# A change to a kernel

A Trainium2 kernel in Tile. Each change is traced through the code before it is run; then its result is given, and at the end why.

## The inputs

From the reference program:

~~~python
D_MODEL = 1024
BATCH = 1
SEQ = 2048
DEPTH = 1
HEAD_DIM = 64
RWKV_HEADS = 8
RWKV_WIDTH = RWKV_HEADS * HEAD_DIM
DECAY_LORA = 32
AAA_LORA = 32
ATTN_HEADS = 8
ATTN_WIDTH = ATTN_HEADS * HEAD_DIM
MIX_WIDTH = RWKV_WIDTH + ATTN_WIDTH
Q_RANK = 256
KV_RANK = 128
IDX_HEADS = 4
IDX_DIM = 64
TOPK_MAX = 256
Q_BLOCK = 128
NORM_EPS = 1e-6
LN_EPS = 1e-5
GN_EPS = 64e-5
SHIFT_SIZES = [RWKV_WIDTH, RWKV_WIDTH, RWKV_WIDTH, DECAY_LORA, AAA_LORA]
SHIFT_COLS = sum(SHIFT_SIZES)
IN_SIZES = [SHIFT_COLS, RWKV_WIDTH, Q_RANK, KV_RANK, IDX_DIM, IDX_HEADS, ATTN_WIDTH]
IN_COLS = sum(IN_SIZES)
SHIFT_SPLITS = np.cumsum(SHIFT_SIZES)[:-1].tolist()
IN_SPLITS = np.cumsum(IN_SIZES)[:-1].tolist()
kernel_name = "hymba_rwkv7_dsa_hybrid"
_drawn_inputs = setup_inputs
def setup_inputs(seed: int = 0) -> dict:
    key = jax.random.key(seed)
    ks = jax.random.split(key, 24)
    L = DEPTH
    f32 = jnp.float32
    nrm = lambda k, shape, scale: scale * jax.random.normal(k, shape, f32)
    gain = lambda k, shape: 1.0 + 0.05 * jax.random.normal(k, shape, f32)
    hd = (L, RWKV_HEADS, HEAD_DIM)
    return {
        "x": nrm(ks[0], (BATCH, SEQ, D_MODEL), 1.0),
        "norm_g": gain(ks[1], (L, D_MODEL)),
        "w_in": nrm(ks[2], (L, D_MODEL, IN_COLS), D_MODEL ** -0.5),
        "mu_shift": jax.random.uniform(ks[3], (L, SHIFT_COLS), f32),
        "w0": jax.random.uniform(ks[4], (L, RWKV_WIDTH), f32, -2.0, 2.0),
        "w_up": nrm(ks[5], (L, DECAY_LORA, RWKV_WIDTH), 0.5 * DECAY_LORA ** -0.5),
        "a0": nrm(ks[6], (L, RWKV_WIDTH), 0.5),
        "a_up": nrm(ks[7], (L, AAA_LORA, RWKV_WIDTH), 0.5 * AAA_LORA ** -0.5),
        "k_k": 0.85 + 0.05 * jax.random.normal(ks[8], hd, f32),
        "k_a": gain(ks[9], hd),
        "r_k": nrm(ks[10], hd, 0.1),
        "gn_g": gain(ks[11], hd),
        "gn_b": nrm(ks[12], hd, 0.02),
        "q_norm_g": gain(ks[13], (L, Q_RANK)),
        "kv_norm_g": gain(ks[14], (L, KV_RANK)),
        "w_uq": nrm(ks[15], (L, Q_RANK, ATTN_WIDTH), Q_RANK ** -0.5),
        "w_uk": nrm(ks[16], (L, ATTN_HEADS, KV_RANK, HEAD_DIM), KV_RANK ** -0.5),
        "w_uv": nrm(ks[17], (L, ATTN_HEADS, KV_RANK, HEAD_DIM), KV_RANK ** -0.5),
        "w_qidx": nrm(ks[18], (L, Q_RANK, IDX_HEADS * IDX_DIM), Q_RANK ** -0.5),
        "kidx_g": gain(ks[19], (L, IDX_DIM)),
        "kidx_b": nrm(ks[20], (L, IDX_DIM), 0.02),
        "w_out": nrm(ks[21], (L, MIX_WIDTH, D_MODEL), MIX_WIDTH ** -0.5),
        "final_g": gain(ks[22], (D_MODEL,)),
    }
def setup_inputs(seed=0):
    import zlib
    import numpy as np
    out = dict(_drawn_inputs(seed))
    spreads = {}
    factors = {'k_k': 200.0,
     'gn_g': 9.408,
     'gn_b': 24.479,
     'q_norm_g': 6.994,
     'kv_norm_g': 8.0,
     'kidx_g': 7.665,
     'kidx_b': 8.0,
     'w_up': 2.828,
     'k_a': 2.845,
     'r_k': 2.78}
    for name, (base, spread) in spreads.items():
        noise = np.random.default_rng([zlib.crc32(name.encode()), seed]).standard_normal(out[name].shape)
        drawn = base * np.exp(spread * noise) if base else spread * noise
        out[name] = __import__('jax').numpy.asarray(drawn.astype(out[name].dtype))
    for name, factor in factors.items():
        out[name] = (out[name] * factor).astype(out[name].dtype)
    return out
~~~

## The kernel

This version passes the check below. Parts that the changes do not touch are left out, as marked.

~~~python
from contextlib import ExitStack, contextmanager
import concourse.bass as bass
import concourse.tile as tile
from concourse import mybir
from concourse._compat import with_exitstack
F32 = mybir.dt.float32
F32R = mybir.dt.float32r
BF16 = mybir.dt.bfloat16
I32 = mybir.dt.int32
U16 = mybir.dt.uint16
F16 = mybir.dt.float16
AF = mybir.ActivationFunctionType
OP = mybir.AluOpType
AX = mybir.AxisListType
PSUM = bass.MemoryType.PSUM
T = 2048
D = 1024
NB = 16
NG = 4
KD = 8
HD = 64
NP = 4
TOPK = 256.0
BIG = 2.0 ** 100
STEPS = 12
LOW = -3.0e38
DEC = 0.6065306597126334
C_R, C_K, C_V, C_WD, C_GR, C_QD, C_KV, C_KI, C_WI, C_GA = (
    0, 512, 1024, 1536, 1600, 2112, 2368, 2496, 2560, 2564)
@with_exitstack
def kernel_body(ctx: ExitStack, tc: tile.TileContext, x, norm_g, w_in, mu_shift, w0, w_up, a0, a_up,
# ... lines 32 to 34 left out
    V, S, G, PE = nc.vector, nc.scalar, nc.gpsimd, nc.tensor
    dma = nc.sync.dma_start
    uid = [0]
    def nm(s):
        uid[0] += 1
        return f"{s}_{uid[0]}"
    consts = ctx.enter_context(tc.tile_pool(name="consts", bufs=1))
    def const(shape, dt, name):
        return consts.tile(shape, dt, name=name, tag=name)
    def dram(shape, dt, name):
        return tc.dram_tile(shape, dt, name=name)
# ... lines 46 to 56 left out
    def on_act(b):
        return b % 2 == 0
    ident = const([128, 128], F32, "ident")
    V.memset(ident, 1.0)
    G.affine_select(ident, ident, pattern=[[1, 128]], base=0, channel_multiplier=-1,
                    compare_op=OP.is_equal, fill=0.0)
# ... lines 63 to 72 left out
    def colvec(ap, n, name):
        t = const([128, n], F32, name)
        dma(t, ap.rearrange("(n p) -> p n", p=128))
        return t
# ... lines 77 to 102 left out
    def rpow(out_ap, in_ap):
        G.tensor_tensor(out_ap, in_ap, mhalf[:in_ap.shape[0], :in_ap.shape[-1]], op=OP.pow)
    def f32(ap):
        return ap.bitcast(F32)
    @contextmanager
    def later():
        old = tc.cur_priority
        tc.cur_priority = old + 1000000
        yield
        tc.cur_priority = old
    def pools(stack, name, side):
        return (stack.enter_context(tc.tile_pool(name=name, bufs=1, side=side, reuse_waits="tile")),
                stack.enter_context(tc.tile_pool(name=name + "p", bufs=1, side=side, space=PSUM, reuse_waits="tile")))
# ... lines 116 to 133 left out
    with tc.tile_pool(name="pB", bufs=1) as pb, tc.tile_pool(name="pBp", bufs=1, space=PSUM) as pbp:
        any_bad = pb.tile([128, 1], F32, name="any_bad", tag="any_bad")
        V.tensor_reduce(any_bad, bad, axis=AX.X, op=OP.max)
        rows = pbp.tile([1, 1], F32, name="rows", tag="rows")
        PE.matmul(rows, any_bad, ones1, start=True, stop=True)
        flag = pb.tile([1, 1], I32, name="flag", tag="flag")
        V.tensor_scalar(flag, rows, 0.5, None, op0=OP.is_gt)
# ... lines 141 to 143 left out
    if dbg:
        for n in dbg:
            v = locals().get(n)
            for i, t in enumerate(v if isinstance(v, list) else [v]):
# ... lines 148 to 151 left out
                o = nc.dram_tensor(f"dbg_{n}_{i}", list(t.shape), t.dtype, kind="ExternalOutput").ap()
                dma(o, t)
class NS:
    def __init__(self, d):
        self.__dict__.update(d)
def picker(e, tls, KI, wi_a, wi_s, fast):
    tc, dma, V, S, G, PE, f32, nm = e.tc, e.dma, e.V, e.S, e.G, e.PE, e.f32, e.nm
# ... lines 159 to 170 left out
        G.affine_select(cmask, cmask, pattern=[[-1, 128]], base=0, channel_multiplier=1,
                        compare_op=OP.is_ge, fill=LOW)
# ... lines 173 to 178 left out
    def queries(j):
# ... lines 180 to 186 left out
        for hp in range(2):
            pq = e.pss.tile([128, 2, 256], F32, name=nm("lg"), tag="lg", bufs=2)
# ... lines 189 to 199 left out
    def scores(b, qh, ql):
# ... lines 201 to 203 left out
        for c0 in range(0, n, 512):
            w = min(512, n - c0)
            wp = max(w, 256)
            for h in range(4):
                lg = e.pss.tile([128, 512], F32, name=nm("lg"), tag="lg", bufs=2)
# ... lines 209 to 223 left out
    def setup_fast():
        for i in range(STEPS + 1):
            V.memset(halves[:, i:i + 1], 0.5 ** (i + 1))
        V.memset(powers[:, 0:1], -1.0)
        V.memset(powers[:, 1:3], -2.0 / 3.0)
        for i in range(8):
            V.memset(iota8[:, i:i + 1], i + 1.0)
    def quick(b, xs, on_act):
        n = (b + 1) * 128
        TE = G if on_act else V
# ... lines 234 to 238 left out
        def col(i, w=1):
            return st[:, i:i + w]
# ... lines 241 to 245 left out
        V.tensor_reduce(col(0), vm, axis=AX.X, op=OP.min)
        V.tensor_reduce(col(1), vm, axis=AX.X, op=OP.max)
# ... lines 248 to 257 left out
        G.tensor_scalar(col(4, 2), col(2, 2) if on_act else col(0, 2), col(9), None, op0=OP.mult)
        G.tensor_tensor(col(4, 2), col(4, 2), col(6, 2), op=OP.mult)
# ... lines 260 to 279 left out
        V.max(out=col(32, 8), in_=xm[:, :n])
        G.tensor_scalar(col(28), col(27), -1.0, TOPK, op0=OP.mult, op1=OP.add)
        G.tensor_scalar(col(29), col(28), 8.0, None, op0=OP.min)
        V.scalar_tensor_tensor(col(40, 8), iota8, col(29), col(32, 8), op0=OP.is_equal, op1=OP.mult)
        V.tensor_reduce(col(30), col(40, 8), axis=AX.X, op=OP.add)
        th = col(30)
        V.tensor_scalar(col(40, 8), col(32, 8), th, 0.0, op0=OP.is_gt, op1=OP.add, accum_out=col(31))
        G.tensor_tensor(col(48), col(28), col(31), op=OP.subtract)
        G.tensor_scalar(col(49), col(48), -BIG, None, op0=OP.mult)
        G.tensor_scalar(col(50), col(48), 0.5, None, op0=OP.is_lt)
# ... lines 290 to 296 left out
    def exact(b, xs, on_act):
# ... lines 298 to 311 left out
        def col(i):
            return st[:, i:i + 1]
# ... lines 314 to 330 left out
        def rejected(cnt0, thr, res):
            c = st[:, cnt0:cnt0 + 16]
            if on_act:
                V.tensor_scalar(c, c, float(n), 0.5, op0=OP.add, op1=OP.mult)
            V.scalar_tensor_tensor(c, c, thr, c, op0=OP.is_lt, op1=OP.mult)
            V.tensor_reduce(col(res), c, axis=AX.X, op=OP.max)
# ... lines 337 to 341 left out
        V.scalar_tensor_tensor(low[:, :n], top[:, :n], col(34), low[:, :n], op0=OP.is_equal, op1=OP.mult)
        search(low, 16, 33, col(38) if on_act else col(37), 35)
        rejected(16, col(37), 39)
        V.tensor_tensor(col(40), col(39), col(37), op=OP.subtract)
        V.tensor_scalar(col(41), col(40), BIG, None, op0=OP.mult)
        ti = tls([128, 2], U16, "ti", 3)
        V.tensor_copy(ti[:, 1:2], col(34))
# ... lines 349 to 354 left out
        V.memset(col(42), 0.0)
        for i, c0 in enumerate(range(0, n, 512)):
            w = min(512, n - c0)
            xc = xs[:, c0:c0 + w]
# ... lines 359 to 369 left out
    def choose(js):
        for j in js:
            qh, ql = queries(j)
            for b in (2 * j, 2 * j + 1):
                xs = scores(b, qh, ql)
                with e.later():
                    (quick if fast else exact)(b, xs, e.on_act(b))
                yield
    def setup():
        setup_s()
        if fast:
            setup_fast()
    return setup, choose
def again(env):
    e = NS(env)
    with ExitStack() as st:
        e.ps_, e.pss = e.pools(st, "pS", "left")
        def tls(shape, dt, tag, bufs=1):
            return e.ps_.tile(shape, dt, name=e.nm(tag), tag=tag, bufs=bufs)
        KI = tls([128, T], F32R, "KI")
        e.G.dma_start(KI, e.d_ki)
        wi = tls([128, 2, NB, 4], F32, "wi")
        e.dma(wi, e.d_wi)
        setup, choose = picker(e, tls, KI, wi[:, 0], wi[:, 1], False)
        setup()
        for _ in choose(range(7, 0, -1)):
            pass
    with ExitStack() as st:
        env["pa"], env["ps"] = e.pools(st, "pT", "left")
        phase_t(env)
    with ExitStack() as st:
        env["pa"], env["ps"] = e.pools(st, "pW", "right")
        phase_w(env)
def phase_as(env):
    e = NS(env)
    nc, tc, pa, ps, dma, V, S, G, PE, f32, rpow, nm = (
        e.nc, e.tc, e.pa, e.ps, e.dma, e.V, e.S, e.G, e.PE, e.f32, e.rpow, e.nm)
    ident = e.ident
    def tl(shape, dt, tag, bufs=1):
        return pa.tile(shape, dt, name=nm(tag), tag=tag, bufs=bufs)
    def pst(shape, tag, bufs=1):
        return ps.tile(shape, F32, name=nm(tag), tag=tag, bufs=bufs)
    def t2(dt=F32):
        return tl([128, 512], dt, "t2", 6)
    def tls(shape, dt, tag, bufs=1):
        return e.ps_.tile(shape, dt, name=nm(tag), tag=tag, bufs=bufs)
    gb = tl([128, D], F32, "gb")
    dma(gb, bass.AP(tensor=e.norm_g.tensor, offset=e.norm_g.offset, ap=[[0, 128], [1, D]]))
    KI = tls([128, T], F32R, "KI")
    wi = tls([128, 2, NB, 4], F32, "wi")
    wi_a, wi_s = wi[:, 0], wi[:, 1]
    setup_s, choose = picker(e, tls, KI, wi_a, wi_s, True)
    carry = tl([128, 13], F32, "carry")
    V.memset(carry, 0.0)
    w2s = tl([128, 2, 512], F32R, "w2s")
    def lora_weights():
        raw = tl([128, KD, 128], F32, "wraw", 1).rearrange("p a b -> p (a b)").rearrange("p (a b) -> p a b", a=2)
        V.memset(raw, 0.0)
        for s in (0, 64):
            dma(raw[s:s + 32, 0, :], e.w_up[0])
            dma(raw[s + 32:s + 64, 1, :], e.a_up[0])
        S.activation(w2s, raw, AF.Copy)
        V.tensor_tensor(w2s[64:128], raw[64:128], f32(w2s)[64:128], op=OP.subtract)
    def load_w(cols, pad=False):
        raw = tl([128, KD, 128], F32, "wraw", 1)
        src = e.w_in[0].rearrange("(k p) c -> p k c", p=128)
        if pad:
            G.memset(raw, 0.0)
        for t0, s0, w in cols:
            dma(raw[:, :, t0:t0 + w], src[:, :, s0:s0 + w])
        wh = tl([128, KD, 128], F32R, "wh", 3)
        wl = tl([128, KD, 128], F32R, "wl", 3)
        S.activation(wh, raw, AF.Copy)
        V.tensor_tensor(wl, raw, f32(wh), op=OP.subtract)
        return wh, wl
    XH, XL = {}, {}
    def x_group(g):
# ... lines 447 to 449 left out
        for tb in range(4 * g, 4 * g + 4):
# ... lines 451 to 458 left out
            for hf in range(2):
                pt = pst([128, 4, 128], "tr", 2)
                for k in range(4):
                    kk = hf * 4 + k
                    PE.transpose(pt[:, k], xt[:, kk * 128:(kk + 1) * 128], ident)
                sl = (slice(None), slice(hf * 4, hf * 4 + 4), slice((tb % 4) * 128, (tb % 4) * 128 + 128))
                S.activation(xh[sl], pt, AF.Copy)
                V.tensor_tensor(xl[sl], pt, f32(xh)[sl], op=OP.subtract)
# ... lines 467 to 469 left out
    def x_again(g):
        XH[g] = tl([128, KD, 512], F32R, "xh", 2)
        XL[g] = tl([128, KD, 512], F32R, "xl", 2)
        G.dma_start(XH[g], e.d_x[g - 2][0])
        G.dma_start(XL[g], e.d_x[g - 2][1])
    def proj(w, g):
        wh, wl = w
        pm = pst([128, 512], "pm", 3)
        for k in range(KD):
            PE.matmul(pm, wh[:, k], XH[g][:, k], start=k == 0, stop=False)
            PE.matmul(pm, wh[:, k], XL[g][:, k], start=False, stop=False)
            PE.matmul(pm, wl[:, k], XH[g][:, k], start=False, stop=k == KD - 1)
        return pm
    def shift(pm, blk, mu, om):
        m1 = tl([128, 513], F32, "m1", 1)
        G.tensor_copy(m1[:, 0:1], carry[:, blk:blk + 1])
        S.activation(m1[:, 1:513], pm, AF.Copy, scale=mu)
        xs = t2()
        V.scalar_tensor_tensor(xs, pm, om, m1[:, 0:512], op0=OP.mult, op1=OP.add)
        G.tensor_copy(carry[:, blk:blk + 1], m1[:, 512:513])
        return xs
    def row_rsqrt(sqs, ncol, scale, eps, floor=None):
        sm = pst([128, 512], "sm", 1)
        rhs = e.ones1 if ncol == 1 else e.ones2
        for tb in range(4):
            for i, sq in enumerate(sqs):
                PE.matmul(sm[:, tb * ncol:(tb + 1) * ncol], sq[:, tb * 128:(tb + 1) * 128], rhs,
                          start=i == 0, stop=i == len(sqs) - 1)
        ss = tl([128, 16], F32, "ss", 2)
        n = 4 * ncol
        if floor is None:
            V.tensor_scalar(ss[:, :n], sm[:, :n], scale, eps, op0=OP.mult, op1=OP.add)
        else:
            V.tensor_scalar(ss[:, :n], sm[:, :n], floor, None, op0=OP.max)
        rs = tl([128, 16], F32, "rs", 2)
        rpow(rs[:, :n], ss[:, :n])
        return rs
    def row_spread(rs, ncol):
        pb = pst([128, 512], "tr", 2)
        w = 128 // ncol
        if ncol == 2:
            rx = t2()
            V.tensor_copy(rx.rearrange("p (a b) -> p a b", b=w), rs[:, :8, None].to_broadcast([128, 8, w]))
        for tb in range(4):
            src = rs[:, tb:tb + 1].to_broadcast([128, 128]) if ncol == 1 else rx[:, tb * 128:tb * 128 + 128]
            PE.transpose(pb[:, tb * 128:(tb + 1) * 128], src, ident)
        return pb
    def split_store(t, dst, sl):
        h = t2(F32R)
        l = t2(F32R)
        S.activation(h, t, AF.Copy)
        V.tensor_tensor(l, t, f32(h), op=OP.subtract)
        dma(dst[0][sl], f32(h))
        dma(dst[1][sl], f32(l))
    def index_proj(g, ws):
        t = t2()
        S.activation(t[0:68], proj(ws[0], g)[0:68], AF.Copy)
        qr, sqs = [], []
        for j in range(2):
            pm = proj(ws[1 + j], g)
            qr.append(t2())
            S.activation(qr[j], pm, AF.Copy)
        return t, qr
    def index_group(g, t, qr):
        sqs = []
        for j in range(2):
            sqs.append(t2())
            S.activation(sqs[j], qr[j], AF.Square)
        rsq = row_rsqrt(sqs, 1, 1.0 / 256, 1e-6)
# ... lines 539 to 548 left out
        ve = tl([128, 4], F32, "bve", 2)
        V.tensor_scalar(ve, mv[:, :, 1], 1e-5, None, op0=OP.add)
        rpow(rs, ve)
        for k in range(4):
            V.tensor_scalar(kn[:, k], pt[:, k][:, None, :].to_broadcast([128, 2, 64]),
                            mv[:, k, 0:1], rs[:, k:k + 1], op0=OP.subtract, op1=OP.mult)
        pk = pst([128, 512], "tr", 2)
# ... lines 556 to 558 left out
        V.tensor_scalar(kf, pk, e.kig, e.kib, op0=OP.mult, op1=OP.add)
# ... lines 560 to 563 left out
        for k in range(4):
            PE.transpose(pt[:, k], t[64:68, k * 128:(k + 1) * 128], ident[64:68, 64:68])
        S.activation(wi_a[:, 4 * g:4 * g + 4], pt, AF.Abs, scale=0.5)
        S.activation(wi_s[:, 4 * g:4 * g + 4], pt, AF.Sign)
        pb = row_spread(rsq, 1)
        for j in range(2):
            V.scalar_tensor_tensor(qr[j], qr[j], e.qgc[:, j:j + 1], pb, op0=OP.mult, op1=OP.mult)
            split_store(qr[j], e.d_cq, (slice(None), j, slice(g * 512, g * 512 + 512)))
    def lora(pm, g):
        xs = shift(pm, 12, e.mu_w, e.om_w)
# ... lines 574 to 578 left out
        V.tensor_tensor(wl, xs, f32(wh), op=OP.subtract)
        def part(p, which, bias, dst):
            def finish():
                pl = pst([128, 512], "tr", 2)
                sl = slice(p * 128, p * 128 + 128)
                PE.matmul(pl, w2s[:, which, sl], wh, start=True, stop=False)
                PE.matmul(pl, w2s[:, which, sl], wl, start=False, stop=True)
                at = t2()
                S.activation(at, pl, AF.Sigmoid, bias=bias[:, p:p + 1])
                dma(dst[p][:, g * 512:g * 512 + 512], at)
            return finish
        return [part(p, *x) for p in range(NP) for x in ((1, e.a0c, e.d_a), (0, e.w0c, e.d_sw))]
    def latent(pm, g):
        t = t2()
# ... lines 593 to 596 left out
        def finish():
            pb = row_spread(rs, 1)
            V.scalar_tensor_tensor(t, t, e.kvgc, pb, op0=OP.mult, op1=OP.mult)
            split_store(t, e.d_ckT, (slice(None), slice(g * 512, g * 512 + 512)))
            pt = pst([128, 4, 128], "tr", 2)
            for k in range(4):
# ... lines 603 to 611 left out
    def keys(p):
        def job(pm, g):
# ... lines 614 to 616 left out
            sq = t2()
            S.activation(sq, ks, AF.Square, scale=e.kkc[:, p:p + 1])
            rs = row_rsqrt([sq], 2, None, None, floor=1e-24)
            def finish():
                pb = row_spread(rs, 2)
                kk = t2()
                V.scalar_tensor_tensor(kk, ks, e.kkc[:, p:p + 1], pb, op0=OP.mult, op1=OP.mult)
                dma(e.d_kk[p][:, gsl], kk)
            return finish
        return job
    def shifted(p, blk, dst):
        def job(pm, g):
            xs = shift(pm, blk + p, e.mu_r[:, blk + p:blk + p + 1], e.om_r[:, blk + p:blk + p + 1])
            dma(dst[p][:, g * 512:g * 512 + 512], xs)
        return job
    def gate(p, dst):
        def job(pm, g):
            sg = t2()
            S.activation(sg, pm, AF.Silu)
            dma(dst[p][:, g * 512:g * 512 + 512], sg)
        return job
    jobs = dict(kv=([(0, C_KV, 128)], latent), lora=([(0, C_WD, 64), (64, C_WD, 64)], lora))
    for p in range(NP):
        c = p * 128
        jobs.update({f"r{p}": ([(0, C_R + c, 128)], shifted(p, 0, e.d_r)), f"gr{p}": ([(0, C_GR + c, 128)], gate(p, e.d_gr)),
                     f"k{p}": ([(0, C_K + c, 128)], keys(p)), f"v{p}": ([(0, C_V + c, 128)], shifted(p, 8, e.d_v)),
                     f"ga{p}": ([(0, C_GA + c, 128)], gate(p, e.d_ga))})
    def visit(gs, rounds, nxt=()):
        late = []
        for i, names in enumerate(rounds):
            some = [(load_w(jobs[n][0]), jobs[n][1]) for n in names.split()]
            for gi, g in enumerate(gs):
                for w, job in some:
                    pm = proj(w, g)
# ... lines 651 to 654 left out
                    if f:
                        late += f if isinstance(f, list) else [f]
                if i == len(rounds) - 1:
                    while late:
                        late.pop(0)()
                    if nxt:
                        x_again(nxt[gi])
            yield
    def index_weights():
        ws = [load_w([(0, C_KI, 64), (64, C_WI, 4)], pad=True)]
        if not hasattr(e, "kig"):
            e.__dict__.update(e.vectors())
            env.update(e.__dict__)
        return ws + [load_w([(0, C_QD + j * 128, 128)]) for j in range(2)]
    def mix(*gens):
        while next(gens[0], gens) is not gens:
            for x in gens[1:]:
                next(x, None)
    order = (2, 3, 0, 1)
    x_group(2)
    ws = index_weights()
    for i, g in enumerate(order):
        t, qr = index_proj(g, ws)
        if i < 3:
            x_group(order[i + 1])
        index_group(g, t, qr)
    lora_weights()
    dma(e.d_ki, f32(KI))
    dma(e.d_wi, wi)
    setup_s()
    shares = choose(range(7, 0, -1))
    for _ in range(2):
        next(shares)
    mix(visit((0, 1), ["r0 gr0 k0", "lora v0 ga0", "kv r1", "gr1 k1", "v1 ga1", "r2 gr2", "k2 v2", "ga2 r3", "gr3 k3",
                       "v3 ga3"], (2, 3)), shares)
    mix(visit((2, 3), ["r0 gr0 k0", "lora v0 ga0", "kv r1", "gr1 k1", "v1 ga1", "r2 gr2", "k2 v2", "ga2 r3", "gr3 k3",
                       "v3 ga3"]), shares)
    for _ in shares:
        pass
def phase_r(env):
    e = NS(env)
    nc, tc, pa, ps, dma, V, S, G, PE, f32, rpow, nm, ident = (
        e.nc, e.tc, e.pr, e.psr, e.dma, e.V, e.S, e.G, e.PE, e.f32, e.rpow, e.nm, e.ident)
    C = 64
    NC = 4
    W = 2 * C
    NU = 2 * NC
    HALF = (slice(0, 64), slice(64, 128))
    def tl(shape, dt, tag, bufs=1):
        return pa.tile(shape, dt, name=nm(tag), tag=tag, bufs=bufs)
    def pst(shape, tag, bufs=1):
        return ps.tile(shape, F32, name=nm(tag), tag=tag, bufs=bufs)
    restart = tl([128, NC, C], F32, "restart")
    V.memset(restart, 1.0)
    V.memset(restart[:, :, 0:1], 0.0)
    mask = tl([128, 2, 2, C], F32, "mask")
    V.memset(mask, 1.0)
    for i in range(2):
        V.memset(mask[HALF[i], i, 0], -1.0)
        for hs in HALF:
            for m, op in ((0, OP.is_gt), (1, OP.is_ge)):
                G.affine_select(mask[hs, i, m], mask[hs, i, m], pattern=[[1, C]], base=0, channel_multiplier=-1,
                                compare_op=op, fill=0.0)
    hsum = tl([128, 2, 64], F32, "hsum")
    V.memset(hsum, 0.0)
    for h in range(2):
        V.memset(hsum[HALF[h], h], 1.0)
    SB = {}
    step = [0] * NP
    for p in range(NP):
        for i in range(2):
            SB[p, i] = tl([128, 2, 64], F32, f"S{p}{i}")
            G.memset(SB[p, i], 0.0)
    fl = lambda t: t.rearrange("p a b -> p (a b)")
    def prep(tq, i):
        sl = slice(tq * W, tq * W + W)
        u = NS(dict(ps=(i, 2 + i), sl=sl, i=i))
        ld = tl([128, 5, NC, C], F32, "ld", 2)
        u.vt = tl([128, 2, C + W], F32, "vt", 2)
        for g, p in enumerate(u.ps):
            dma(ld[:, :, 2 * g:2 * g + 2].rearrange("p i a b -> p i (a b)"), e.d_rw[p][:, :, sl])
            if tq:
                dma(u.vt[:, g], e.d_v[p][:, tq * W - C:tq * W + W])
            else:
                dma(u.vt[:, g, C:], e.d_v[p][:, sl])
        if not tq:
            G.memset(u.vt[:, :, 0:C], 0.0)
        sw, kk, a, r, k = (ld[:, n] for n in range(5))
        u.r = r
        half = [slice(2 * g, 2 * g + 2) for g in range(2)]
        L = tl([128, NC, C], F32, "L")
        V.tensor_tensor_scan(fl(L), fl(restart), fl(sw), 0.0, OP.mult, OP.add)
        eL = tl([128, NC, C + 1], F32, "eL")
        G.memset(eL[:, :, 0:1], 1.0)
        S.activation(eL[:, :, 1:], L, AF.Exp, scale=-DEC)
        S.activation(L, L, AF.Exp, scale=DEC)
        u.eC = tl([128, NC], F32, "eC", 4)
        G.tensor_copy(u.eC, eL[:, :, C])
        u.X = tl([128, NC, 2, C], F32, "X", 4)
        u.BK = tl([128, NC, 2, C], F32, "BK", 2)
        bp, kp = u.BK[:, :, i], u.BK[:, :, 1 - i]
        G.tensor_tensor(bp, kk, a, op=OP.mult)
        for p, hf in zip(u.ps, half):
            V.tensor_scalar(a[:, hf], a[:, hf], e.kac[:, p:p + 1], e.oka[:, p:p + 1], op0=OP.mult, op1=OP.add)
        V.tensor_tensor(k, k, a, op=OP.mult)
        V.tensor_tensor(kp, k, L, op=OP.mult)
        G.tensor_tensor(bp, bp, L, op=OP.mult)
        V.tensor_tensor(u.X[:, :, 0], kk, eL[:, :, 0:C], op=OP.mult)
        V.tensor_tensor(u.X[:, :, 1], r, eL[:, :, 1:], op=OP.mult)
        u.E = tl([128, 2, NC, 2 * C], F32, "E", 4)
        mk = mask[:, i].rearrange("p a b -> p (a b)")[:, None, :].to_broadcast([128, NC, 2 * C])
        for h in range(2):
            pe = pst([128, NC, 2 * C], "rp", 1)
            for c in range(NC):
                PE.matmul(pe[:, c], u.BK[HALF[h], c].rearrange("p a b -> p (a b)"),
                          u.X[HALF[h], c].rearrange("p a b -> p (a b)"), start=True, stop=True)
            V.tensor_tensor(u.E[:, h], pe, mk, op=OP.mult)
        for p, hf in zip(u.ps, half):
            V.scalar_tensor_tensor(r[:, hf], r[:, hf], e.rkc[:, p:p + 1], k[:, hf], op0=OP.mult, op1=OP.mult)
        return u
    def prep2(u):
        pb = pst([128, 2, W], "rp", 1)
        PE.matmul(fl(pb), fl(hsum), fl(u.r), start=True, stop=True)
        u.bv = tl([128, 2, W], F32, "bv", 4)
        V.tensor_tensor(u.bv, pb, u.vt[:, :, C:], op=OP.mult)
        u.BT = tl([128, NC, 128], F32, "BT", 4)
        u.SV = tl([128, NC, 128], F32, "SV", 4)
        G.memset(u.SV[HALF[u.i]], 0.0)
        pt = pst([128, NC, 128], "rp", 1)
        for c in range(NC):
            PE.transpose(pt[:, c], u.BK[:, c].rearrange("p a b -> p (a b)"), ident)
        S.activation(u.BT, pt, AF.Copy)
        pt = pst([128, NC, 128], "rp", 1)
        for c in range(NC):
            g, o = divmod(c, 2)
            if u.i:
                PE.transpose(pt[0:64, c], u.vt[:, g, (o + 1) * C:(o + 2) * C], ident)
            else:
                PE.transpose(pt[:, c], u.vt[:, g, o * C:o * C + 128], ident)
        hs = HALF[1 - u.i]
        S.activation(u.SV[hs], pt[hs], AF.Copy)
    def inverse(us):
        du = e.dram([2, 2, NU, 32, 32], F32, nm("du"))
        dx = e.dram([2, 2, NU, 32, 32], F32, nm("dx"))
        A = tl([128, 32, 32], F32, "A")
        for i, u in enumerate(us):
            for k in range(2):
                ps_ = slice(64 * i + k * 32, 64 * i + k * 32 + 32)
                dma(du[k, i].rearrange("u s t -> s u t"),
                    u.E[ps_, :, :, k * 32:k * 32 + 32].rearrange("s h c t -> s (h c) t"))
        for j in range(4):
            dma(A[32 * j:32 * j + 32], du.rearrange("k i u s t -> (k i u) s t"))
        Xr = tl([128, 8, 32], F32, "Xr")
        G.memset(Xr, 0.0)
        for j in range(4):
            G.memset(Xr.rearrange("p i t -> p (i t)")[32 * j:32 * j + 32, j:256:36], 1.0)
        tmp = tl([128, 8, 32], F32, "Xtmp")
        for s in range(31):
            m, w = s // 4 + 1, 31 - s
            G.tensor_tensor(tmp[:, :m, :w], Xr[:, :m, s:s + 1].to_broadcast([128, m, w]),
                            A[:, s:s + 1, s + 1:].to_broadcast([128, m, w]), op=OP.mult)
            G.tensor_tensor(Xr[:, :m, s + 1:], Xr[:, :m, s + 1:], tmp[:, :m, :w], op=OP.add)
        dv = dx.rearrange("k i u (r j) t -> j (k i u) r t", j=4)
        for j in range(4):
            dma(dv[j], Xr[32 * j:32 * j + 32])
        TT = tl([128, NU, 64], F32, "TT", 2)
        for i in range(2):
            G.memset(TT[64 * i + 32:64 * i + 64, :, 0:32], 0.0)
            for k in range(2):
                dma(TT[64 * i + 32 * k:64 * i + 32 * k + 32, :, k * 32:k * 32 + 32],
                    dx[k, i].rearrange("u s t -> s u t"))
        return TT
    def merge(us, TT):
        XT = tl([128, NU, 32], F32, "XT")
        pm = tl([128, NU, 32], F32, "pm")
        pp = pst([128, NU, 32], "ch0", 1)
        q = [slice(32 * n, 32 * n + 32) for n in range(4)]
        for i, u in enumerate(us):
            V.transpose(XT[q[2 * i]], TT[q[2 * i], :, 0:32])
            for v in range(NU):
                PE.matmul(pp[q[2 * i + 1], v], u.E[q[2 * i], v // NC, v % NC, 32:64], XT[q[2 * i], v],
                          start=True, stop=True)
            S.activation(pm[q[2 * i + 1]], pp[q[2 * i + 1]], AF.Copy)
        pq = pst([128, NU, 32], "ch0", 1)
        for i, u in enumerate(us):
            for v in range(NU):
                PE.matmul(pq[q[2 * i], v], pm[q[2 * i + 1], v], TT[q[2 * i + 1], v, 32:64], start=True, stop=True)
            S.activation(TT[q[2 * i], :, 32:64], pq[q[2 * i]], AF.Copy)
    def chain(us, TT, y, g, o):
        c = 2 * g + o
        ch = "ch0"
        S0, S1 = [], []
        for u in us:
            p = u.ps[g]
            S0.append(SB[p, step[p] % 2])
            step[p] += 1
            S1.append(SB[p, step[p] % 2])
        flat = lambda t: t.rearrange("p a b -> p (a b)")
        def read(plane, tag):
            pr = pst([128, 128], tag, 1)
            for i, u in enumerate(us):
                for h in range(2):
                    PE.matmul(pr[HALF[i], HALF[h]], u.E[:, h, c, plane * C:plane * C + C], u.SV[:, c, HALF[h]],
                              start=h == 0, stop=False, skip_group_check=True)
                PE.matmul(pr[HALF[i]], u.X[:, c, plane], flat(S0[i]), start=False, stop=True, skip_group_check=True)
            return pr
        R = tl([128, 128], F32, "R", 2)
        V.tensor_copy(R, read(0, ch))
        pz = pst([128, 128], ch, 1)
        SP = []
        for i, u in enumerate(us):
            SP.append(tl([128, 2, 64], F32, "SP", 4))
            S.activation(SP[i], S0[i], AF.Copy, scale=u.eC[:, c:c + 1])
            for h in range(2):
                PE.matmul(pz[HALF[i], HALF[h]], TT[HALF[i], h * NC + c], R[HALF[i], HALF[h]], start=True, stop=True)
            S.activation(u.SV[HALF[i], c], pz[HALF[i]], AF.Copy, scale=-1.0)
        pS = pst([128, 2, 64], ch, 1)
        for i, u in enumerate(us):
            for h in range(2):
                PE.matmul(pS[HALF[h], i], u.BT[:, c, HALF[h]], u.SV[:, c, HALF[h]], start=True, stop=True)
            for h in range(2):
                hs = HALF[h]
                V.scalar_tensor_tensor(S1[i][hs, h], pS[hs, i], u.eC[hs, c:c + 1], SP[i][hs, h],
                                       op0=OP.mult, op1=OP.add)
        S.activation(y[:, c], read(1, "py"), AF.Copy)
    def tail(us, y):
        yv = y.rearrange("t c (h i) -> t (c h) i", h=2)
        st = tl([128, 3, NU], F32, "gst", 2)
        V.tensor_reduce(st[:, 0], yv, axis=AX.X, op=OP.add)
        V.tensor_scalar(st[:, 0], st[:, 0], 1.0 / 64, None, op0=OP.mult)
        bc = lambda a: a[:, :, None].to_broadcast([128, NU, 64])
        V.tensor_tensor(yv, yv, bc(st[:, 0]), op=OP.subtract)
        sq = tl([128, NU, 64], F32, "ysq")
        S.activation(sq, yv, AF.Square)
        V.tensor_reduce(st[:, 1], sq, axis=AX.X, op=OP.add)
        V.tensor_scalar(st[:, 1], st[:, 1], 1.0 / 64, 64e-5, op0=OP.mult, op1=OP.add)
        rpow(st[:, 2], st[:, 1])
        V.tensor_tensor(yv, yv, bc(st[:, 2]), op=OP.mult)
        pt = pst([128, NC, 2, C], "py", 1)
        for c in range(NC):
            PE.transpose(pt[:, c].rearrange("p a b -> p (a b)"), y[:, c], ident)
        for i, u in enumerate(us):
            yo = tl([128, 2, W], F32, "yo", 1)
            gr = tl([128, 2, W], F32, "gr")
            for g, p in enumerate(u.ps):
                dma(gr[:, g], e.d_gr[p][:, u.sl])
                S.activation(yo[:, g].rearrange("p (a b) -> p a b", a=2), pt[:, 2 * g:2 * g + 2, i], AF.Identity,
                             scale=e.gng[:, p:p + 1], bias=e.gnb[:, p:p + 1])
            G.tensor_tensor(yo, yo, u.bv, op=OP.add)
            G.tensor_tensor(yo, yo, gr, op=OP.mult)
            for g, p in enumerate(u.ps):
                dma(e.d_y[p][:, u.sl], yo[:, g])
    def prepare(n):
        us = [prep(n, i) for i in range(2)]
        TT = inverse(us)
        for u in us:
            prep2(u)
        return us, TT
    N = T // W
    nxt = prepare(0)
    for n in range(N):
        us, TT = nxt
        merge(us, TT)
        if n + 1 < N:
            nxt = prepare(n + 1)
        y = tl([128, NC, 128], F32, "y", 2)
        for o in range(2):
            for g in range(2):
                chain(us, TT, y, g, o)
        with e.later():
            tail(us, y)
def phase_t(env):
    e = NS(env)
    nc, tc, pa, ps, dma, V, S, G, PE, f32, rpow, nm, ident = (
        e.nc, e.tc, e.pa, e.ps, e.dma, e.V, e.S, e.G, e.PE, e.f32, e.rpow, e.nm, e.ident)
    QB = 2
    W = QB * 128
    def tl(shape, dt, tag, bufs=1):
        return pa.tile(shape, dt, name=nm(tag), tag=tag, bufs=bufs)
    def pst(shape, tag, bufs=1):
        return ps.tile(shape, F32, name=nm(tag), tag=tag, bufs=bufs)
    ckT = [tl([128, T], F32R, f"ckT{i}") for i in range(2)]
    ck = [tl([128, NB, 128], F32R, f"ck{i}") for i in range(2)]
    for i in range(2):
        G.dma_start(ckT[i], e.d_ckT[i])
        G.dma_start(ck[i], e.d_ck[i])
    tr = lambda: tl([128, 512], F32, "sc", 10)
    wuk = tr().rearrange("p (h d) -> p h d", h=8)
    dma(wuk, e.w_uk[0].rearrange("h r d -> r h d"))
    wuq = [tr() for k in range(2)]
    for k in range(2):
        dma(wuq[k], e.w_uq[0, k * 128:k * 128 + 128, :])
    wuv = tr().rearrange("p (h d) -> p h d", h=8)
    dma(wuv, e.w_uv[0].rearrange("h r d -> r h d"))
    ukT = tr().rearrange("p (a b) -> p a b", a=NP)
    uqT = [tr().rearrange("p (a b) -> p a b", a=NP) for k in range(2)]
    pt = pst([128, 4, 128], "tr", 2)
    for p in range(NP):
        PE.transpose(pt[:, p], wuk[:, 2 * p:2 * p + 2].rearrange("p a b -> p (a b)"), ident)
    S.activation(ukT, pt, AF.Copy, scale=0.125)
    for k in range(2):
        pt = pst([128, 4, 128], "tr", 2)
        for p in range(NP):
            PE.transpose(pt[:, p], wuq[k][:, p * 128:p * 128 + 128], ident)
        S.activation(uqT[k], pt, AF.Copy)
    wch = tl([128, 2, 8, 128], F32R, "wch")
    wcl = tl([128, 2, 8, 128], F32R, "wcl")
    for k in range(2):
        for h in range(2):
            hs = slice(h * 64, h * 64 + 64)
            pt = pst([128, 4, 128], "tr", 2)
            for p in range(NP):
                PE.matmul(pt[:, p], uqT[k][hs, p], ukT[hs, p], start=True, stop=True)
            S.activation(wch[:, k, h::2], pt, AF.Copy)
            V.tensor_tensor(wcl[:, k, h::2], pt, f32(wch)[:, k, h::2], op=OP.subtract)
    uvh = tl([128, NP, 3, 64], F32R, "uvh")
    uvl = tl([128, NP, 3, 64], F32R, "uvl")
    for h in range(2):
        S.activation(uvh[:, :, 2 * h], wuv[:, h::2], AF.Copy)
# ... lines 974 to 978 left out
    G.affine_select(sel0, sel0, pattern=[[2, 2], [1, 2], [0, 64]], base=0, channel_multiplier=-1,
                    compare_op=OP.is_equal, fill=0.0)
# ... lines 981 to 983 left out
    def group(g):
        gsl = slice(g * W, g * W + W)
        cqs[g] = []
        for i in range(2):
            c = tl([128, 2, W], F32R, f"cq{i}", 1)
            G.dma_start(c, e.d_cq[i][:, :, gsl])
            cqs[g].append(c)
    def mask_in(g):
        for qb in range(QB * g, QB * g + QB):
            mks[qb] = tl([128, T], BF16, "mk", 3)
            dma(mks[qb][:, :(qb + 1) * 128], e.d_mask[qb])
    def onto(g, p):
# ... lines 996 to 999 left out
        ql = tl([128, 2, W], F32R, "ql", 2)
        pq = pst([128, 2, W], "om", 1)
        for h in range(2):
            for k in range(2):
                PE.matmul(pq[:, h], wch[:, k, 2 * p + h], cq[0][:, k], start=k == 0, stop=False)
                PE.matmul(pq[:, h], wch[:, k, 2 * p + h], cq[1][:, k], start=False, stop=False)
                PE.matmul(pq[:, h], wcl[:, k, 2 * p + h], cq[0][:, k], start=False, stop=k == 1)
        S.activation(qh, pq, AF.Copy)
        V.tensor_tensor(ql, pq, f32(qh), op=OP.subtract)
        return qh, ql
    def attend(g, p, qh, ql):
# ... lines 1011 to 1013 left out
        sums = tl([128, QB, 2], F32, "sums", 2)
        rs = tl([128, QB, 2, 2], F32R, "rs", 2)
        sums4 = tl([128, QB, 2, 4], F32, "sums4", 2)
        for q in range(QB):
# ... lines 1018 to 1020 left out
            PR = []
            for h in range(2):
                parts = []
                mx = tl([128, 8], F32, "mx", 4)
                for nt, c0 in enumerate(range(0, n, 512)):
                    w = min(512, n - c0)
                    wp = max(w, 256)
                    pS = pst([128, 512], "s", 2)
                    PE.matmul(pS[:, :wp], qh[:, h, qs], ckT[0][:, c0:c0 + wp], start=True, stop=False)
                    PE.matmul(pS[:, :wp], qh[:, h, qs], ckT[1][:, c0:c0 + wp], start=False, stop=False)
                    PE.matmul(pS[:, :wp], ql[:, h, qs], ckT[0][:, c0:c0 + wp], start=False, stop=True)
                    sc = tl([128, 512], F32, "sc", 10)
                    V.tensor_tensor_reduce(out=sc[:, :w], in0=pS[:, :w], in1=mks[qb][:, c0:c0 + w],
                                           scale=1.0, scalar=LOW, op0=OP.add, op1=OP.max,
                                           accum_out=mx[:, nt:nt + 1])
                    parts.append((sc, w))
                nt = len(parts)
                V.tensor_reduce(mx[:, 4:5], mx[:, :nt], axis=AX.X, op=OP.max, negate=True)
                for i, (sc, w) in enumerate(parts):
                    S.activation(sc[:, :w], sc[:, :w], AF.Exp, bias=mx[:, 4:5], accum_out=sums4[:, q, h, i:i + 1])
                V.tensor_reduce(sums[:, q, h:h + 1], sums4[:, q, h, :nt], axis=AX.X, op=OP.add)
                PR.append(parts)
            po = pst([128, 2, 128], "om", 1)
            for kb in range(0, qb + 1, 2):
# ... lines 1045 to 1054 left out
                for i in range(m):
                    rh = th[:, i].rearrange("p a b -> p (a b)")
                    PE.matmul(pof, ck[0][:, kb + i], rh, start=kb + i == 0, stop=False)
                    PE.matmul(pof, ck[1][:, kb + i], rh, start=False, stop=False)
                for i in range(m):
                    rl = tw[:, i].rearrange("p a b -> p (a b)")
                    PE.matmul(pof, ck[0][:, kb + i], rl, start=False, stop=kb + i == qb)
            S.activation(oh[:, :, qs], po, AF.Copy)
            V.tensor_tensor(ol[:, :, qs], po, f32(oh)[:, :, qs], op=OP.subtract)
# ... lines 1064 to 1071 left out
        S.activation(rh, rsT, AF.Copy)
        PE.matmul(pb, sel, rh, start=True, stop=True)
        ga = tl([128, W], F32, "ga", 1)
        dma(ga, e.d_ga[p][:, gsl])
        V.tensor_tensor(ga, ga, pb, op=OP.mult)
        for h in range(2):
            uh = uvh[:, p, h:h + 2].rearrange("p a b -> p (a b)")
            ul = uvl[:, p, h:h + 2].rearrange("p a b -> p (a b)")
            PE.matmul(pv, uh, oh[:, h], start=h == 0, stop=False)
            PE.matmul(pv, uh, ol[:, h], start=False, stop=False)
            PE.matmul(pv, ul, oh[:, h], start=False, stop=h == 1)
        V.tensor_tensor(ga, ga, pv, op=OP.mult)
        dma(e.d_y[4 + p][:, gsl], ga)
    items = [(g, p) for g in range(T // W) for p in range(NP)]
    nxt = onto(*items[0])
    for i, (g, p) in enumerate(items):
        if p == 0:
            mask_in(g)
        cur = nxt
        if i + 1 < len(items):
            nxt = onto(*items[i + 1])
        attend(g, p, *cur)
def phase_w(env):
    e = NS(env)
    nc, tc, pa, ps, dma, V, S, G, PE, f32, rpow, nm, ident = (
        e.nc, e.tc, e.pa, e.ps, e.dma, e.V, e.S, e.G, e.PE, e.f32, e.rpow, e.nm, e.ident)
    def tl(shape, dt, tag, bufs=1):
        return pa.tile(shape, dt, name=nm(tag), tag=tag, bufs=bufs)
    def pst(shape, tag, bufs=1):
        return ps.tile(shape, F32, name=nm(tag), tag=tag, bufs=bufs)
# ... lines 1102 to 1111 left out
    for tb in range(NB):
# ... lines 1113 to 1119 left out
        V.tensor_tensor(yl, yr, f32(yh), op=OP.subtract)
        xr = tl([128, D], F32, "xr", 1)
        dma(xr, e.x[0, ts, :])
        for hf in range(2):
            ds = slice(hf * 512, hf * 512 + 512)
            po = pst([128, 512], "po", 3)
            for m in range(8):
                PE.matmul(po, yh[:, m], wh[:, m, ds], start=m == 0, stop=False)
                PE.matmul(po, yh[:, m], wl[:, m, ds], start=False, stop=False)
            for m in range(8):
                PE.matmul(po, yl[:, m], wh[:, m, ds], start=False, stop=m == 7)
            V.tensor_tensor(xr[:, ds], po, xr[:, ds], op=OP.add)
        st = tl([128, 4], F32, "st", 3)
# ... lines 1133 to 1137 left out
_INS = ['x', 'norm_g', 'w_in', 'mu_shift', 'w0', 'w_up', 'a0', 'a_up', 'k_k', 'k_a', 'r_k', 'gn_g', 'gn_b',
        'q_norm_g', 'kv_norm_g', 'w_uq', 'w_uk', 'w_uv', 'w_qidx', 'kidx_g', 'kidx_b', 'w_out', 'final_g']
_OUTS = [((1, 2048, 1024), 'float32')]
def kernel(**inputs):
    import numpy as _np
    import concourse.bacc as _bacc
    import concourse.tile as _tile
    from concourse import mybir as _mybir
    from concourse.bass_utils import run_bass_kernel_spmd as _run
    nc = _bacc.Bacc("TRN2", target_bir_lowering=False, num_devices=1)
    arrays, args = {}, []
    for name in _INS:
        a = _np.ascontiguousarray(inputs[name])
        arrays[f"in_{name}_dram"] = a
        args.append(nc.dram_tensor(f"in_{name}_dram", a.shape, _mybir.dt.from_np(a.dtype), kind="ExternalInput").ap())
    for i, (shape, dtype) in enumerate(_OUTS):
        dt = _mybir.dt.from_np(_np.dtype(dtype))
        args.append(nc.dram_tensor(f"out_{i}_dram", shape, dt, kind="ExternalOutput").ap())
    with _tile.TileContext(nc, schedule_with_timeline_sim=True) as tc:
        kernel_body(tc, *args)
    r = _run(nc, [arrays], core_ids=[0])
    return r.results[0]["out_0_dram"]
~~~

## The check

Each version is built for the chip and then run in the instruction-level simulator with its race detector on. The run must end, and the outputs must be finite and agree with the reference within bounds. A version can fail by a data race, a semaphore race, a deadlock, NaN or inf, wrong values, a read of memory that it has not written, or a refusal by the build. The simulator fills memory that was never written with NaN and refuses most reads of bytes that still belong to an earlier tile. Tile gives a tile its slot at its first write; tiles of one tag take their slots in the order in which the code first writes them, while other ready work may be reordered; a deadlock over slots is found when the kernel is built. The race detector takes semaphore waits and drains, with what follows from them, as order. Queue order serves between TensorE's matmuls and transposes, except in the row-tile case below; on another engine it does not order a compute instruction's write after an earlier compute instruction's read, whatever the distance. It also counts as data races, when nothing orders them, two engines on one PSUM bank and 32-partition quadrant, reads included; two matmuls from different row tiles of one tiling mode into one bank and quadrant; and two Pool instructions in which different Q7 cores both read or both write the same 16 partitions, the cores being counted from each operand's start partition. A wait on an engine's compute instruction covers its earlier compute instructions. Most reads of SBUF or PSUM bytes last written under another tensor's name are refused, padding included.

## Change 1, to the kernel above

~~~diff
--- before.py
+++ after.py
@@ -700,6 +700,7 @@
     W = 2 * C
     NU = 2 * NC
     HALF = (slice(0, 64), slice(64, 128))
+    ORDER = mybir.DependencyInfo(mybir.DependencyClass.NoSync, mybir.DependencyReason.DATA)
     def tl(shape, dt, tag, bufs=1):
         return pa.tile(shape, dt, name=nm(tag), tag=tag, bufs=bufs)
     def pst(shape, tag, bufs=1):
@@ -719,14 +720,12 @@
     V.memset(hsum, 0.0)
     for h in range(2):
         V.memset(hsum[HALF[h], h], 1.0)
-    SB = {}
-    step = [0] * NP
-    for p in range(NP):
-        for i in range(2):
-            SB[p, i] = tl([128, 2, 64], F32, f"S{p}{i}")
-            G.memset(SB[p, i], 0.0)
+    SB = []
+    for j in range(2):
+        SB.append(tl([128, 2, 2, 2, 64], F32, f"S{j}"))
+        G.memset(SB[j], 0.0)
     fl = lambda t: t.rearrange("p a b -> p (a b)")
-    def prep(tq, i):
+    def prep(tq, i, eC):
         sl = slice(tq * W, tq * W + W)
         u = NS(dict(ps=(i, 2 + i), sl=sl, i=i))
         ld = tl([128, 5, NC, C], F32, "ld", 2)
@@ -748,7 +747,7 @@
         G.memset(eL[:, :, 0:1], 1.0)
         S.activation(eL[:, :, 1:], L, AF.Exp, scale=-DEC)
         S.activation(L, L, AF.Exp, scale=DEC)
-        u.eC = tl([128, NC], F32, "eC", 4)
+        u.eC = eC[:, i]
         G.tensor_copy(u.eC, eL[:, :, C])
         u.X = tl([128, NC, 2, C], F32, "X", 4)
         u.BK = tl([128, NC, 2, C], F32, "BK", 2)
@@ -780,6 +779,8 @@
         u.BT = tl([128, NC, 128], F32, "BT", 4)
         u.SV = tl([128, NC, 128], F32, "SV", 4)
         G.memset(u.SV[HALF[u.i]], 0.0)
+        bk = u.BK.rearrange("p c a b -> p c (a b)")
+        G.tensor_tensor(bk, bk, u.eC[:, :, None].to_broadcast([128, NC, 2 * C]), op=OP.mult)
         pt = pst([128, NC, 128], "rp", 1)
         for c in range(NC):
             PE.transpose(pt[:, c], u.BK[:, c].rearrange("p a b -> p (a b)"), ident)
@@ -827,7 +828,7 @@
     def merge(us, TT):
         XT = tl([128, NU, 32], F32, "XT")
         pm = tl([128, NU, 32], F32, "pm")
-        pp = pst([128, NU, 32], "ch0", 1)
+        pp = pst([128, NU, 32], "ch", 1)
         q = [slice(32 * n, 32 * n + 32) for n in range(4)]
         for i, u in enumerate(us):
             V.transpose(XT[q[2 * i]], TT[q[2 * i], :, 0:32])
@@ -835,48 +836,50 @@
                 PE.matmul(pp[q[2 * i + 1], v], u.E[q[2 * i], v // NC, v % NC, 32:64], XT[q[2 * i], v],
                           start=True, stop=True)
             S.activation(pm[q[2 * i + 1]], pp[q[2 * i + 1]], AF.Copy)
-        pq = pst([128, NU, 32], "ch0", 1)
+        pq = pst([128, NU, 32], "ch", 1)
         for i, u in enumerate(us):
             for v in range(NU):
                 PE.matmul(pq[q[2 * i], v], pm[q[2 * i + 1], v], TT[q[2 * i + 1], v, 32:64], start=True, stop=True)
             S.activation(TT[q[2 * i], :, 32:64], pq[q[2 * i]], AF.Copy)
-    def chain(us, TT, y, g, o):
-        c = 2 * g + o
-        ch = "ch0"
-        S0, S1 = [], []
-        for u in us:
-            p = u.ps[g]
-            S0.append(SB[p, step[p] % 2])
-            step[p] += 1
-            S1.append(SB[p, step[p] % 2])
-        flat = lambda t: t.rearrange("p a b -> p (a b)")
+    def chain(us, TT, eC, y, n, o):
+        j = (2 * n + o) % 2
+        S0, S1 = SB[j], SB[1 - j]
+        slots = [(i, g, h) for g in range(2) for h in range(2) for i in range(2)]
         def read(plane, tag):
-            pr = pst([128, 128], tag, 1)
-            for i, u in enumerate(us):
-                for h in range(2):
-                    PE.matmul(pr[HALF[i], HALF[h]], u.E[:, h, c, plane * C:plane * C + C], u.SV[:, c, HALF[h]],
-                              start=h == 0, stop=False, skip_group_check=True)
-                PE.matmul(pr[HALF[i]], u.X[:, c, plane], flat(S0[i]), start=False, stop=True, skip_group_check=True)
+            pr = pst([128, 2, 128], tag, 1)
+            first = {}
+            for g, i in ((0, 0), (0, 1), (1, 0), (1, 1)):
+                m = PE.matmul(pr[HALF[i], g], us[i].X[:, 2 * g + o, plane], fl(S0[:, i, g]),
+                              start=i not in first, stop=False, skip_group_check=True)
+                if i in first:
+                    tc.add_manual_dep(m.ins, first[i].ins.name, ORDER, reason="first of its half")
+                else:
+                    first[i] = m
+            for i, g, h in slots:
+                m = PE.matmul(pr[HALF[i], g, HALF[h]], us[i].E[:, h, 2 * g + o, plane * C:plane * C + C],
+                              us[i].SV[:, 2 * g + o, HALF[h]], start=False, stop=True, skip_group_check=True)
+                tc.add_manual_dep(m.ins, first[i].ins.name, ORDER, reason="first of its half")
             return pr
-        R = tl([128, 128], F32, "R", 2)
-        V.tensor_copy(R, read(0, ch))
-        pz = pst([128, 128], ch, 1)
-        SP = []
+        R = tl([128, 2, 128], F32, "R")
+        V.tensor_copy(R, read(0, "ch"))
+        SP = tl([128, 2, 2, 64], F32, "SP")
+        for h in range(2):
+            V.tensor_tensor(SP[HALF[h]], S0[HALF[h], :, :, h],
+                            eC[HALF[h]].rearrange("p i (g o) -> p i g o", o=2)[:, :, :, o:o + 1].to_broadcast([64, 2, 2, 64]),
+                            op=OP.mult)
+        pz = pst([128, 2, 128], "ch", 1)
+        for i, g, h in slots:
+            PE.matmul(pz[HALF[i], g, HALF[h]], TT[HALF[i], h * NC + 2 * g + o], R[HALF[i], g, HALF[h]],
+                      start=True, stop=True)
         for i, u in enumerate(us):
-            SP.append(tl([128, 2, 64], F32, "SP", 4))
-            S.activation(SP[i], S0[i], AF.Copy, scale=u.eC[:, c:c + 1])
-            for h in range(2):
-                PE.matmul(pz[HALF[i], HALF[h]], TT[HALF[i], h * NC + c], R[HALF[i], HALF[h]], start=True, stop=True)
-            S.activation(u.SV[HALF[i], c], pz[HALF[i]], AF.Copy, scale=-1.0)
-        pS = pst([128, 2, 64], ch, 1)
-        for i, u in enumerate(us):
-            for h in range(2):
-                PE.matmul(pS[HALF[h], i], u.BT[:, c, HALF[h]], u.SV[:, c, HALF[h]], start=True, stop=True)
-            for h in range(2):
-                hs = HALF[h]
-                V.scalar_tensor_tensor(S1[i][hs, h], pS[hs, i], u.eC[hs, c:c + 1], SP[i][hs, h],
-                                       op0=OP.mult, op1=OP.add)
-        S.activation(y[:, c], read(1, "py"), AF.Copy)
+            S.activation(u.SV[HALF[i], o::2], pz[HALF[i]], AF.Copy, scale=-1.0)
+        pS = pst([128, 2, 2, 64], "ch", 1)
+        for i, g, h in slots:
+            PE.matmul(pS[HALF[h], i, g], us[i].BT[:, 2 * g + o, HALF[h]], us[i].SV[:, 2 * g + o, HALF[h]],
+                      start=True, stop=True)
+        for h in range(2):
+            V.tensor_tensor(S1[HALF[h], :, :, h], pS[HALF[h]], SP[HALF[h]], op=OP.add)
+        S.activation(y[:, o::2], read(1, "py"), AF.Copy)
     def tail(us, y):
         yv = y.rearrange("t c (h i) -> t (c h) i", h=2)
         st = tl([128, 3, NU], F32, "gst", 2)
@@ -905,22 +908,22 @@
             for g, p in enumerate(u.ps):
                 dma(e.d_y[p][:, u.sl], yo[:, g])
     def prepare(n):
-        us = [prep(n, i) for i in range(2)]
+        eC = tl([128, 2, NC], F32, "eC", 2)
+        us = [prep(n, i, eC) for i in range(2)]
         TT = inverse(us)
         for u in us:
             prep2(u)
-        return us, TT
+        return us, TT, eC
     N = T // W
     nxt = prepare(0)
     for n in range(N):
-        us, TT = nxt
+        us, TT, eC = nxt
         merge(us, TT)
         if n + 1 < N:
             nxt = prepare(n + 1)
         y = tl([128, NC, 128], F32, "y", 2)
         for o in range(2):
-            for g in range(2):
-                chain(us, TT, y, g, o)
+            chain(us, TT, eC, y, n, o)
         with e.later():
             tail(us, y)
 def phase_t(env):
~~~

### Trace

1. The diff, hunk by hunk.
- `ORDER`: a NoSync dependency descriptor.
- `SB`: eight `[128,2,64]` state tiles become `S0`, `S1` of `[128,2,2,2,64]`, indexed `[p,i,g,h,v]`; `step` goes.
- `prep`: `u.eC = eC[:, i]`, a slice of a shared tile.
- `prep2`: GpSimd multiplies `BK` (tag `BK`, bufs 2) in place by `u.eC`.
- `merge`: PSUM tag `ch0` becomes `ch`.
- `chain`: both `g` in one call; `pr`, `pz` `[128,2,128]`, `pS` `[128,2,2,64]`; `R`, `SP` at bufs 1; new start flags and manual edges.
- `prepare` and main loop: `eC` `[128,2,NC]` bufs 2; one `chain` per `o`.

2. State ping-pong. Old: pair `p = u.ps[g] = i + 2g` stepped once per `(n,o)`. New: `j = (2*n+o) % 2 = o`. n=0,o=0 reads `SB[0]`, writes `SB[1]`; o=1 reads `SB[1]`, writes `SB[0]`; n=7 and n=15 repeat this. Both tiles are memset whole. Only the diagonal `S1[HALF[h], :, :, h]` is rewritten, so the off-diagonal blocks stay zero. `fl(S0[:, i, g])` merges `h` (step 64) and `v` into 128 contiguous columns. The sequence equals the old one.

3. Is the decay applied once? Old: `S1 = pS*eC + S0*eC`, with `pS = BT[:,c,HALF[h]].T @ SV`, whose output partition is the channel. `BT[:,c]` is the transpose of `BK[:,c]`, so the channel is the partition of `BK`. Scaling `bk[p,c,:]` by `eC[p,c]` scales row p of `pS` by the same factor. New: `S1 = pS + SP`, `SP = S0*eC`. The view `"p i (g o) -> p i g o"` at index o gives c = 2g+o: o=1 picks c=1 and 3. `BT` has no reader besides the `pS` matmuls. Magnitude: `BK` carries `exp(+DEC*L)`, at most about exp(0.61*64), near 1e17, and `eC` shrinks it; all finite in fp32, only the rounding order moves.

4. Does the in-place scaling overtake the `E` matmuls? `PE.matmul(pe[:, c], u.BK[HALF[h], c]...)` in `prep` is traced before `prep2`; the write follows a TensorE read of the same tile, and Tile emits that wait. The transposes then wait on the GpSimd write. Both units' `BK` tiles are live until `prep2`, two slots, as before. `bk` and the broadcast both start at partition 0, so each Q7 core keeps its own 16 partitions. Neighbours on GpSimd: before it `G.memset(u.SV[HALF[u.i]], 0.0)`, unchanged and on another tile; after it the next `SV` memset. The Trainium skill, GPSIMD Engine Reference, warns that consecutive Pool instructions are no barrier between cores; here the producers `G.tensor_tensor(bp, ...)` and `G.tensor_copy(u.eC, ...)` also span 0..127, so writer and reader are the same core.

5. `eC` slots. Each `prepare(n)` writes both `eC[:,0]` and `eC[:,1]`, 4 columns each, before any read. Trace order: `prepare(0)`, `prepare(1)`, chains 0, `prepare(2)`. Slot 0 is released by the `SP` reads of n=0, which need nothing from `prepare(2)`. Two slots of two units equal the old four.

6. PSUM space and tags. `pr`, `pz`, `pS` are 256 fp32 columns, 1 KiB, inside one bank; tags stay `rp`, `ch`, `py`, three banks. Tag `ch` runs `pp`, `pq`, `pr`, `pz`, `pS` in one slot. `pr` is freed by the `R` copy, `pz` by the `SV` activations, `pS` by the two adds, none of which needs a later tile of the tag. `py`: `read(1)` twice, then `pt` in `tail`, each released by its own readers. No cycle forms. SBUF: `S` 4 KiB before and after; `R` 1 KiB both; `SP` falls from 2 KiB to 1 KiB.

7. Written-bits in `read`. The Trainium skill, PSUM, states that a first matmul clears the bits of the whole bank on the quadrants it writes, and that later ones overwrite where clear and add where set. Trips: (g0,i0) start, partitions 0-63, columns 0-127; (g0,i1) start, partitions 64-127, other quadrants, so the first group's bits survive; (g1,i0) and (g1,i1) without start, columns 128-255, bits clear, overwrite. The eight `E` matmuls add onto 64-column blocks.

Could an `E` matmul for g=1 run before the X matmul for g=1? They write overlapping bytes, so Tile keeps trace order; either order would also sum correctly once the start matmul has run. That the g=1 writes come after the g=0 start is also stated by `tc.add_manual_dep(m.ins, first[i].ins.name, ORDER, ...)`, whose arguments run from the later instruction to the earlier one's name. The Trainium skill, TensorE, states that matmuls start and end in program order, so a queue edge is enough. All twelve contract over 128 partitions: one row tile. Each byte's last writer has `stop=True`.

8. Row tiles in `pz`. With `slots`, i is innermost: (i0) operands at partitions 0-63, output 0-63; (i1) operands at 64-127, output 64-127. Two row tiles alternate into one bank. Is that the counted race? It needs the same bank and quadrant; i0 writes quadrants 0-1 and i1 quadrants 2-3 only. Within one half all matmuls share a row tile. Each is start and stop on its own columns, and clearing bits leaves data intact. The mode-change from `pr` is separated by the wait for `R`.

9. Engines on one bank. `S.activation(u.SV[HALF[i], o::2], pz[HALF[i]], ...)` reads half i after its four writers; other-half matmuls hit other quadrants. `o::2` gives c = o, o+2, matching g = 0, 1; shapes `[64,2,128]` agree. `pS[HALF[h], i, g]` contracts over 128 partitions, single-shot, and each add reads `pS[HALF[h]]` after all four (i,g) writers. `y[:, o::2]` over o = 0, 1 covers c = 0..3 before `tail`.

10. Operand legality. The `SP` multiply has two SBUF inputs, both starting at `HALF[h]`, the same quadrant. Shapes are `[64,2,2,64]`, three free dims, steps 256, 128, 1. The add takes one PSUM input. `S0[..., h]` indexes the fourth dim, leaving `[64,2,2,64]`. `SP` halves are both written before being read.

11. Removed blocks. The per-unit `SP` activation and `scalar_tensor_tensor` go; their waits are regenerated from tile accesses. `read(1)` of call o reads `S0`, which call o+1 rewrites as `S1`; that write-after-read is on one tile and tracked. `read(0)` uses `SV[:,c]` with the zeroed half, and the overwrite by ScalarE follows through `R` and `pz`. The pool setup for `psr` is left out.

12. Weighing. No step reached a fault: the arithmetic is equivalent, space does not grow, slots form no cycle. The riskiest new access is `PE.matmul(pr[HALF[i], g], ..., start=i not in first, ...)` for g=1, which depends on cleared bits; the `add_manual_dep` to `first[i]` closes it. The residual risks are a builder check on the interleaved groups or the manual edges. The forecast is a pass.

Verdict before the run: it passes the check (chance of passing: 77 in 100).

### Result

The version passed the check.

## Why change 1 passed

A near version failed with a data race:

~~~text
PsumBankConflict: PSUM bank conflict (core 0): PE WRITE(py_1318_7861) and the earlier PE WRITE(py_1318_7861) both use PSUM bank 7, partitions 64-95, and nothing orders them: the earlier instruction is PE instruction #3352 and engine PE is only synchronized with PE instructions through #3341. PSUM collision: two Tensor Engine matmuls from different row tiles (stationary operands at SBUF partitions 0 and 64, tiling mode 64x64) write the same PSUM bank quadrant (partitions 64-127 and 64-127) without ordering. The PE array runs different row tiles of one tiling mode concurrently; on trn2 this is NRT error 1004 (PSUM_COLLISION) at 4 or more fp32 columns per matmul and silently wrong sums at 1-2 c [cut]
~~~

From that version to this one:

~~~diff
--- before.py
+++ after.py
@@ -723,5 +723,5 @@
     SB = []
     for j in range(2):
-        SB.append(tl([128, 2, 2, 64], F32, f"S{j}"))
+        SB.append(tl([128, 2, 2, 2, 64], F32, f"S{j}"))
         G.memset(SB[j], 0.0)
     fl = lambda t: t.rearrange("p a b -> p (a b)")
@@ -849,6 +849,6 @@
             pr = pst([128, 2, 128], tag, 1)
             first = {}
-            for i, g, h in slots:
-                m = PE.matmul(pr[HALF[i], g, HALF[h]], us[i].X[HALF[h], 2 * g + o, plane], S0[HALF[h], i, g],
+            for g, i in ((0, 0), (0, 1), (1, 0), (1, 1)):
+                m = PE.matmul(pr[HALF[i], g], us[i].X[:, 2 * g + o, plane], fl(S0[:, i, g]),
                               start=i not in first, stop=False, skip_group_check=True)
                 if i in first:
@@ -861,9 +861,11 @@
                 tc.add_manual_dep(m.ins, first[i].ins.name, ORDER, reason="first of its half")
             return pr
-        R = tl([128, 2, 128], F32, "R", 2)
+        R = tl([128, 2, 128], F32, "R")
         V.tensor_copy(R, read(0, "ch"))
-        SP = tl([128, 2, 2, 64], F32, "SP", 2)
-        V.tensor_tensor(SP, S0, eC.rearrange("p i (g o) -> p i g o", o=2)[:, :, :, o:o + 1].to_broadcast([128, 2, 2, 64]),
-                        op=OP.mult)
+        SP = tl([128, 2, 2, 64], F32, "SP")
+        for h in range(2):
+            V.tensor_tensor(SP[HALF[h]], S0[HALF[h], :, :, h],
+                            eC[HALF[h]].rearrange("p i (g o) -> p i g o", o=2)[:, :, :, o:o + 1].to_broadcast([64, 2, 2, 64]),
+                            op=OP.mult)
         pz = pst([128, 2, 128], "ch", 1)
         for i, g, h in slots:
@@ -876,5 +878,6 @@
             PE.matmul(pS[HALF[h], i, g], us[i].BT[:, 2 * g + o, HALF[h]], us[i].SV[:, 2 * g + o, HALF[h]],
                       start=True, stop=True)
-        V.tensor_tensor(S1, pS, SP, op=OP.add)
+        for h in range(2):
+            V.tensor_tensor(S1[HALF[h], :, :, h], pS[HALF[h]], SP[HALF[h]], op=OP.add)
         S.activation(y[:, o::2], read(1, "py"), AF.Copy)
     def tail(us, y):
~~~

The easiest place to break was the state matmul in `read`. The near version used `us[i].X[HALF[h], 2 * g + o, plane]` with `S0[HALF[h], i, g]`, so the row tile followed h while the output `pr[HALF[i], g, HALF[h]]` followed i. For i=1, g=0, h=0 has operands at partition 0 and h=1 at partition 64, and both write partitions 64-127 of one bank. That matches the message on `py_1318_7861` ("partitions 0 and 64, tiling mode 64x64"). These two are likely the pair, with only NoSync edges between them.

The rule comes from the message, and the Trainium skill, PSUM, agrees: unordered TensorE writes from different row tiles of one tiling mode into one bank and quadrant collide.

This version keeps `PE.matmul(pr[HALF[i], g], us[i].X[:, 2 * g + o, plane], fl(S0[:, i, g]), ...)`. It contracts over all 128 partitions, one row tile, as the original `flat(S0[i])` matmul did. The heads stay apart because the state is `[128, 2, 2, 2, 64]`, memset to zero, and only `S1[HALF[h], :, :, h]` is rewritten.

The `pz` matmuls do use two row tiles, but operands and output both follow `HALF[i]`, so the quadrants differ. The same skill page also quotes a stricter vendor rule, per whole bank. The original `pz` has that pattern too; on the chip it is not run.

The trace in hindsight. One detail of step 4 is false: the next `SV` memset follows only the first unit's multiply; after the second unit's, the code reaches `G.memset(eL[:, :, 0:1], 1.0)` or the `rpow` of `tail` first. Nothing rested on it. Step 7 decided it with "All twelve contract over 128 partitions: one row tile" (4 state matmuls plus 8 `E` matmuls), supported by the zero off-diagonal blocks of step 2 and the quadrant count of step 8. Step 12 ranked the written-bits as the riskiest point, but the near version's run failed on row tiles, which step 7 closed in one sentence. The pass settles both open doubts: the build accepts the interleaved groups and the manual edges. Step 7 took the argument direction of `add_manual_dep` from outside the printed code. A version without those edges is not run. Step 11 marked the `psr` pool setup as left out and rested nothing on it.

To carry over. When a change slices matmul operands into 64-partition halves or merges several groups into one PSUM tile, list each matmul's operand start partition against its output quadrants. Two different operand starts of one tiling mode must not write the same bank and quadrant with only queue order between them.
